# A change to a kernel

A Trainium2 kernel in Tile for eight cores. Each change is traced through the code before it is run; then its result is given, and at the end why.

## The inputs

From the reference program:

~~~python
D_MODEL = 1024
BATCH = 1
SEQ = 512
DEPTH = 1
EPS = 1e-6
GLA_HEADS = 4
GLA_DK = 64
GLA_DV = 128
GLA_GATE_RANK = 16
GLA_TAU = 16.0
GLA_CHUNK = 64
DSA_HEADS = 8
DSA_Q_RANK = 256
DSA_KV_RANK = 128
DSA_HEAD_DIM = 64
DSA_V_DIM = 64
IDX_HEADS = 8
IDX_DIM = 32
DSA_TOPK_MAX = 256
Q_BLOCK = 128
MLSTM_HEADS = 4
MLSTM_DQK = 64
MLSTM_DV = 128
MLSTM_CONV = 4
MLSTM_CHUNK = 64
N_EXPERTS = 64
TOP_K = 6
N_GROUPS = 8
TOPK_GROUPS = 4
EXPERT_FF = 256
SHARED_FF = 256
ROUTED_SCALE = 2.5
TOKEN_BLOCK = 128
GLA_QK = GLA_HEADS * GLA_DK
GLA_V = GLA_HEADS * GLA_DV
DSA_V = DSA_HEADS * DSA_V_DIM
MLSTM_QK = MLSTM_HEADS * MLSTM_DQK
MLSTM_V = MLSTM_HEADS * MLSTM_DV
IN_SIZES = (GLA_QK, GLA_QK, GLA_V, GLA_V, GLA_GATE_RANK,
            DSA_Q_RANK, DSA_KV_RANK, IDX_DIM, IDX_HEADS,
            MLSTM_QK, MLSTM_QK, MLSTM_V, MLSTM_HEADS, MLSTM_HEADS, MLSTM_V,
            3 * D_MODEL)
N_IN = sum(IN_SIZES)
kernel_name = 'hybrid_gla_dsa_mlstm_moe'
~~~

The reference program's inputs, by name, type and shape, before any split over the cores:

~~~text
x: bfloat16 [1, 512, 1024]
c: bfloat16 [1, 1024]
ada_w: bfloat16 [1, 1024, 6144]
ada_b: bfloat16 [1, 6144]
norm_mix: bfloat16 [1, 1024]
norm_ffn: bfloat16 [1, 1024]
w_in: bfloat16 [1, 1024, 6592]
gla_w_a2: bfloat16 [1, 16, 256]
gla_b_a: bfloat16 [1, 256]
gla_norm: bfloat16 [1, 512]
dsa_norm_q: bfloat16 [1, 256]
dsa_norm_kv: bfloat16 [1, 128]
dsa_w_uq: bfloat16 [1, 256, 8, 64]
dsa_w_uk: bfloat16 [1, 128, 8, 64]
dsa_w_uv: bfloat16 [1, 128, 8, 64]
dsa_w_qi: bfloat16 [1, 256, 8, 32]
mlstm_conv: bfloat16 [1, 4, 512]
mlstm_b_i: bfloat16 [1, 4]
mlstm_b_f: bfloat16 [1, 4]
mlstm_norm: bfloat16 [1, 512]
w_up_a: bfloat16 [1, 512, 1024]
w_up_b: bfloat16 [1, 512, 1024]
w_up_c: bfloat16 [1, 512, 1024]
w_o: bfloat16 [1, 1024, 1024]
router_w: bfloat16 [1, 1024, 64]
router_bias: bfloat16 [1, 64]
exp_w_gate: bfloat16 [1, 64, 1024, 256]
exp_w_up: bfloat16 [1, 64, 1024, 256]
exp_w_down: bfloat16 [1, 64, 256, 1024]
sh_w_gate: bfloat16 [1, 1024, 256]
sh_w_up: bfloat16 [1, 1024, 256]
sh_w_down: bfloat16 [1, 256, 1024]
norm_final: bfloat16 [1024]
~~~

## The kernel

This version passes the check below. Parts that the changes do not touch are left out, as marked.

~~~python
import ml_dtypes
import numpy as np
import concourse.bass as bass
import concourse.tile as tile
from concourse import mybir
F32 = mybir.dt.float32
BF = mybir.dt.bfloat16
F16 = mybir.dt.float16
I32 = mybir.dt.int32
ALU = mybir.AluOpType
ACT = mybir.ActivationFunctionType
AX = mybir.AxisListType
GROUPS = [list(range(8))]
NEG = -1.0e30
EPS = 1e-6
_DBG = None
def input_shard_spec():
    all8 = ("core_a", "core_b", "hbm")
# ... lines 19 to 27 stand in the diff
    cols = {}
    cols["ident"] = np.eye(128)
    cols["fold"] = (p[:, None] % 64 == p[None, :] % 64).astype(float)
    cols["off10"] = ((p[:, None] < 64) & (p[None, :] == p[:, None] + 64)).astype(float)
    lm = np.zeros((128, 7, 64))
    s = np.arange(64)[:, None]
    t = np.arange(64)[None, :]
    lm[:64, 0] = s == t
    for l in range(1, 7):
        b = 1 << l
        lm[:64, l] = (s // b == t // b) & (s % b < b // 2) & (t % b >= b // 2)
    cols["lmask"] = lm.reshape(128, 448)
    b4 = np.zeros((128, 4))
    b4[:4] = np.eye(4)
    cols["b4"] = b4
    cols["jm"] = (p[:, None] // 64 == np.arange(2)[None, :]).astype(float)
    hs = np.zeros((128, 2, 128))
# ... lines 45 to 47 left out
    cols["hsel"] = hs.reshape(128, 256)
    ca = np.zeros((128, 64))
    ca[:64] = np.where(s <= t, 0.0, NEG)
    cols["caus"] = ca
    sl = np.zeros((128, 4, 2, 64))
# ... lines 53 to 58 left out
    for k, v in cols.items():
        off[k] = (n, v.shape[1])
        n += v.shape[1]
        parts.append(v)
    return np.concatenate(parts, axis=1).astype(np.float32), off, sl[:2].reshape(2, 512)
def _core_table():
    p = np.arange(128)
    rows = []
    poss = []
    off = {}
    for r in range(8):
        cols = {}
        j = np.arange(256)[None, :]
        tt = (p % 64)[:, None]
        sidx = (p // 64)[:, None] * 256 + j
        cols["cmask"] = np.where(sidx <= 64 * r + tt, 0.0, NEG)
        rel = np.arange(512) - 64 * r
        poss.append(np.stack([rel // 16, rel % 16]))
        R = np.arange(8)
        tri = ((R[None, :] > R[:, None]) & (R[None, :] < r)).astype(float)
        cols["tri"] = np.broadcast_to(tri.reshape(1, 64), (128, 64))
# ... lines 80 to 86 stand in the diff
            off[k] = (n, v.shape[1])
            n += v.shape[1]
            parts.append(v)
        rows.append(np.concatenate(parts, axis=1))
    return np.stack(rows).astype(np.float32), off, np.stack(poss)
def kernel(tc, ins, outs):
    nc = tc.nc
    V, S, G, T = nc.vector, nc.scalar, nc.gpsimd, nc.tensor
    Q = nc.sync
    out = outs[0]
    ctab_np, coff, slope_np = _const_table()
    ptab_np, poff, pos_np = _core_table()
    ctab_d = nc.inline_tensor(ctab_np, name="ctab")
    ptab_d = nc.inline_tensor(ptab_np, name="ptab")
    fh_np = np.zeros((128, 2, 128))
    pp_ = np.arange(128)
    for s_ in range(2):
        fh_np[:, s_] = (pp_[:, None] // 64 == s_) & (pp_[:, None] % 64 == pp_[None, :] % 64)
    fh_d = nc.inline_tensor(fh_np.reshape(128, 256).astype(ml_dtypes.bfloat16), name="fhd")
# ... lines 106 to 111 stand in the diff
    from contextlib import ExitStack
    outer = ExitStack()
    with outer:
        P = outer.enter_context(tc.tile_pool(name="persist", bufs=1))
        PS = outer.enter_context(tc.tile_pool(name="psum", bufs=2, space=bass.MemoryType.PSUM))
        PJ = outer.enter_context(tc.tile_pool(name="psumj", bufs=2, space=bass.MemoryType.PSUM))
        PD = outer.enter_context(tc.tile_pool(name="psumd", bufs=4, space=bass.MemoryType.PSUM))
        def ps(dt=F32):
            n = 512 if dt == F32 else 1024
            return PS.tile([128, n], dt, tag="ps", name="ps")
        def pj2(dt=F32):
            return PJ.tile([128, 512], dt, tag="pj", name="pj")
        def pq4(dt=F32):
            n = 512 if dt == F32 else 1024
            return PD.tile([128, n], dt, tag="pd", name="pd")
        def dbg(name, ap):
            if _DBG is not None:
# ... lines 129 to 134 stand in the diff
            return SC.tile(shape, dt, tag="s2k", name=name)
        def allgather(*pairs):
            with tc.collective(replica_groups=GROUPS, shared_outs=[d for d, _ in pairs], sems=1) as c:
                (recv,) = c.sems
                inc = 0
                for d, s_ in pairs:
                    inc += c.remote_dma_broadcast_einops(d, s_, remote_sem=recv, repeat="R p f -> S p R f")
                c.wait_inc(recv, inc, acquire=[d for d, _ in pairs])
        def alltoall(dst, src_, pat):
            with tc.collective(replica_groups=GROUPS, shared_outs=[dst], sems=1) as c:
                (recv,) = c.sems
                inc = c.remote_dma_broadcast_einops(dst, src_, remote_sem=recv, rearrange=pat)
                c.wait_inc(recv, inc, acquire=[dst])
        ms = ExitStack()
        ET = mybir.EngineType
        ms.enter_context(tc.manual_schedule(engines={ET.PE, ET.Activation, ET.DVE, ET.SP, ET.Pool}))
        rows1 = M_.tile([22, 128], BF, name="rows1")
        identb = P.tile([128, 128], BF, name="identb")
        xn = M_.tile([67, 1024], BF, name="xn")
        xb = W("x")[0].rearrange("(b r) d -> b r d", b=8)
        Q.dma_start(identb[:], idb_d[:])
        S.dma_start(rows1[0:8, :], W("c")[0].rearrange("(a b) -> a b", b=128))
        S.dma_start(rows1[8:14, :], W("ada_b")[0].rearrange("(a b) -> a b", b=128))
        S.dma_start(rows1[14:22, :], W("norm_mix")[0].rearrange("(a b) -> a b", b=128))
        Q.dma_start(xn[0:64, :], xb[bass.ds(pid, 1), :, :].rearrange("o r d -> (o r) d"))
        adaw = []
        def adachunk(i):
            t_ = WS.tile([128, 8, 520], BF, tag="w", name="adaw")
            Q.dma_start(t_[:, :, 0:384], W("ada_w")[0].rearrange("(k p) n -> p k n", p=128)[:, :, i * 384:i * 384 + 384])
            adaw.append(t_)
        adachunk(0)
        adachunk(1)
        Q.dma_start(xn[64:67, :], xb[bass.ds((pid + 7) % 8, 1), 61:64, :].rearrange("o r d -> (o r) d"))
        win = W("w_in")[0].rearrange("(k p) n -> p k n", p=128)
        def wchunk(c0, c1, after=None):
            t_ = WS.tile([128, 8, 520], BF, tag="w", name="wch")
            if after is not None:
                S.copy(t_[0:1, 0, 0:1], after)
            Q.dma_start(t_[:, :, 0:c1 - c0], win[:, :, c0:c1])
            return t_
# ... lines 175 to 180 left out
        for k, c in rsrc:
            a = W(k)
# ... lines 183 to 192 left out
        G.dma_start(bif[:, 0:1], W("mlstm_b_i").rearrange("o h -> h o"))
        G.dma_start(bif[:, 1:2], W("mlstm_b_f").rearrange("o h -> h o"))
        G.dma_start(wa2[:], W("gla_w_a2")[0])
        G.dma_start(convw[:], W("mlstm_conv")[0].rearrange("k (a b) -> (k a) b", b=128))
        ctab = P.tile([128, ctab_np.shape[1]], F32, name="ctab")
        ptab = P.tile([128, ptab_np.shape[2]], F32, name="ptab")
# ... lines 199 to 205 left out
            o, w = coff[k]
            return ctab[:, o:o + w]
        def pc_(k):
            o, w = poff[k]
            return ptab[:, o:o + w]
        ident = cc_("ident")
        onest = P.tile([128, 128], F32, name="onest")
        G.memset(onest[:], 1.0)
        ones = onest[:]
        z = M_.tile([128, 3, 64], F32, name="z")
        G.memset(z[:, 2, :], 0.0)
        STM = M_.tile([128, 260], F32, name="STM")
# ... lines 218 to 224 stand in the diff
            with nc.named_scope("fl." + key):
                for _ in range(FILL.get(key, 0)):
                    T.matmul(t_[:, c0:c0 + 128], identb[:], identb[:], start=True, stop=True)
        def rsqrt(pool, name, src_, w, parts=128, scale=None, eps=EPS):
            va = pool.tile([parts, w], F32, name=name + "_var")
            r = pool.tile([parts, w], F32, name=name + "_r")
            t_ = pool.tile([parts, w], F32, name=name + "_t")
            if scale is None:
                V.tensor_scalar(va[:], src_, eps, None, op0=ALU.add)
            else:
                V.tensor_scalar(va[:], src_, scale, eps, op0=ALU.mult, op1=ALU.add)
            V.tensor_single_scalar(r[:].bitcast(I32), va[:].bitcast(I32), 1, op=ALU.logical_shift_right)
            V.tensor_scalar(r[:].bitcast(I32), r[:].bitcast(I32), -1.0, float(0x5F3759DF), op0=ALU.mult, op1=ALU.add)
            for _ in range(2):
                V.tensor_tensor(t_[:], r[:], r[:], op=ALU.mult)
                V.scalar_tensor_tensor(t_[:], t_[:], -0.5, va[:], op0=ALU.mult, op1=ALU.mult)
                V.scalar_tensor_tensor(r[:], t_[:], 1.5, r[:], op0=ALU.add, op1=ALU.mult)
# ... lines 242 to 244 left out
        pvt = ps(BF)
        T.transpose(pvt[:, 0:22], rows1[:], identb[0:22, 0:22])
        vec1 = P.tile([128, 22], F32, name="vec1")
        V.tensor_copy(vec1[:], pvt[:, 0:22])
        cst = M_.tile([128, 8], F32, name="cst")
        S.activation(cst[:], vec1[:, 0:8], ACT.Tanh, scale=0.5)
        S.activation(sqx[:], xn[:], ACT.Square, accum_out=ssq[:])
# ... lines 252 to 255 left out
        pmod = ps()
        fl("mod0", pmod, 128)
        for m in range(6):
            if m == 3:
                fl("mod1", pmod, 128)
# ... lines 261 to 264 left out
        V.tensor_reduce(mod_own[:], pmod[:, 0:12].rearrange("p (m two) -> p m two", two=2), axis=AX.X, op=ALU.add)
        V.scalar_tensor_tensor(mod_own[:], mod_own[:], 0.5, vec1[:, 8:14], op0=ALU.mult, op1=ALU.add)
        V.tensor_copy(wqi[0:1, 0, 0:1], mod_own[0:1, 0:1])
        Q.dma_start(wqi[:], W("dsa_w_qi")[0].rearrange("(k p) h d -> p k (h d)", p=128))
        Q.dma_start(wsm[:, :, 0:16], win[:, :, 1536:1552])
        Q.dma_start(wsm[:, :, 16:24], win[:, :, 3000:3008])
        Q.dma_start(ctab[:], ctab_d[:])
        mod = P.tile([128, 8, 6], F32, name="mod")
# ... lines 273 to 277 left out
        V.tensor_scalar(dg[:, 0, :], identb[0:67, 0:67], r1[:], None, op0=ALU.mult)
        V.scalar_tensor_tensor(dg[:, 1, :], identb[0:67, 0:67], r1[:], dg[:, 0, :], op0=ALU.mult, op1=ALU.subtract)
        pxr = [pq4(), pq4()]
        def pxs(k):
            return pxr[k // 4][:, (k % 4) * 67:(k % 4) * 67 + 67]
        fl("xT", pxr[1])
# ... lines 284 to 287 left out
        V.tensor_copy(kdup[:], w0[:, :, 384:416].unsqueeze(2).to_broadcast([128, 8, 4, 32]))
        wqd = M_.tile([128, 2, 8, 4, 32], BF, name="wqd", tag="a4")
        A1 = P.tile([128, 8], F32, name="A1")
# ... lines 291 to 294 left out
        for k in range(4):
            V.tensor_scalar(h[:, k, :], pxs(k), A1[:, k:k + 1], sh1[:, k:k + 1], op0=ALU.mult, op1=ALU.add)
            S.activation(h[:, k + 4, :], pxs(k + 4), ACT.Identity, scale=A1[:, k + 4:k + 5], bias=sh1[:, k + 4:k + 5])
        for hf in range(2):
            sl_ = slice(4 * hf, 4 * hf + 4)
            S.copy(HL[:, sl_, 0, :], h[:, sl_, 0:64])
# ... lines 301 to 303 left out
        pvt2 = ps(BF)
        T.transpose(pvt2[:, 0:NR], rows[0:NR, :], identb[0:NR, 0:NR])
        vec = P.tile([128, 64], F32, name="vec")
        S.copy(vec[:, 0:NR], pvt2[:, 0:NR])
        for k in range(2):
            V.tensor_copy(wqd[:, k], wqi[:, k, :].rearrange("p (h d) -> p h d", d=32).unsqueeze(2).to_broadcast([128, 8, 4, 32]))
# ... lines 310 to 316 left out
        def projA(wt, offs):
            pp = pj2()
# ... lines 319 to 321 left out
        def projF(wt):
            pp = pj2()
# ... lines 324 to 327 left out
        def projN(dst, wt):
            pp = pj2()
# ... lines 330 to 332 left out
            S.copy(dst, pp[0:64, :])
            S.copy(lo_[:], pp[64:128, :])
# ... lines 335 to 337 left out
        pk = pq4()
        fl("kk", pk, 128)
        accT(pk[:, 0:64], lambda k: kdup[:, k, :, :].rearrange("p a b -> p (a b)"))
        KKb = M_.tile([128, 64], BF, name="KKb")
        S.copy(KKb[:], pk[:, 0:64])
        for o in (32, 96):
            V.tensor_tensor(KKb[o:o + 32, :], pk[o:o + 32, 0:64], KKb[o:o + 32, :], op=ALU.subtract)
        KX = M_.tile([128, 8, 64], BF, name="KX")
        allgather((KX[:], KKb[:]))
        pj = pq4()
        for i in range(2):
            accT(pj[:, i * 64:i * 64 + 64], lambda k, i=i: w0[:, k, i * 128:i * 128 + 128])
        c3h = M_.tile([128, 3, 64], BF, name="c3h")
        c3l = M_.tile([128, 3, 64], BF, name="c3l")
        for i in range(2):
            S.activation(c3h[:, i, :], pj[:, i * 64:i * 64 + 64], ACT.Copy, scale=vec[:, i:i + 1])
            V.scalar_tensor_tensor(c3l[:, i, :], pj[:, i * 64:i * 64 + 64], vec[:, i:i + 1], c3h[:, i, :], op0=ALU.mult, op1=ALU.subtract)
        pw = ps()
        accT(pw[:, 64:128], lambda k: w0[:, k, 256:384])
        pqi = pq4()
        fl("qi", pqi)
# ... lines 359 to 367 left out
        S.copy(Qb[:], pqi[:])
# ... lines 369 to 371 left out
        for j in range(2):
            S.copy(wix[64 * j:64 * j + 64, :], pwv[0:64, :, j])
        w5 = wchunk(2488, 3000, Qb[0:1, 0:1])
        Q.dma_start(ptab[:], ptab_d[:][bass.ds(pid, 1), :, :].rearrange("o p n -> (o p) n"))
        ww = [wchunk(0, 512)]
        ckr = M_.tile([128, 64], F32, name="ckr")
        S.copy(ckr[:], pw[:, 64:128])
        S.copy(HH[:, :, 0, :], h[:, :, 64:67])
        V.tensor_tensor(HH[:, :, 1, :], h[:, :, 64:67], HH[:, :, 0, :], op=ALU.subtract)
        sq3 = M_.tile([128, 3, 64], F32, name="sq3")
        S.activation(sq3[:, 0:2, :], v4(pj[:, 0:128]), ACT.Square, scale=1.0 / 16)
        S.activation(sq3[:, 2, :], ckr[:], ACT.Square, scale=128.0 ** -0.5)
# ... lines 384 to 423 left out
        cum = M_.tile([128, 3, 64], F32, name="cum")
# ... lines 425 to 482 left out
        def g_topk():
# ... lines 484 to 502 left out
            eq = scr([128, 256], F32, "eq")
# ... lines 504 to 559 left out
        def g_att():
# ... lines 561 to 581 left out
            for g in range(4):
                pl = pls[g]
                V.tensor_reduce(sx[:, g, 0:1], pl[:], axis=AX.X, op=ALU.max, negate=True)
                pb = M_.tile([128, 512], F16, name="pb", bufs=4)
# ... lines 586 to 595 left out
            for st in range(4):
                pt_ = pts[st // 2]
                of = (st % 2) * 512
# ... lines 599 to 630 left out
        def g_proj():
            cw = M_.tile([128, 4, 4], F32, name="cw")
            pcw = PJ.tile([128, 1024], BF, tag="pj", name="pcw")
# ... lines 634 to 693 left out
            for c in range(6):
# ... lines 695 to 698 left out
                else:
                    nm = ("w_up_c", "w_up_a", "w_up_b")[c - 3]
                    t_ = WS.tile([128, 4, 1024], BF, tag="w", name=nm)
# ... lines 702 to 716 left out
        def g_ml():
            pa = ps()
# ... lines 719 to 750 left out
        def g_gla():
# ... lines 752 to 754 left out
            pt = ps()
# ... lines 756 to 764 left out
        def g_glai():
            for l in range(1, 7):
                b = 1 << l
                nb = 128 // b
# ... lines 769 to 789 left out
            for i in range(2):
                for j in range(2):
# ... lines 792 to 796 left out
                    sm = scr([64, 7, 64], F32, "sm")
# ... lines 798 to 805 left out
        def g_cml():
            STMA = o["STMA"]
            tri = pc_("tri").rearrange("p (a b) -> p a b", b=8)
            mt = M_.tile([4, 8, 8], F32, name="mt")
# ... lines 810 to 834 left out
            S.copy(wM[:], pwm[:, 0:16].rearrange("p (a b) -> p a b", b=8))
# ... lines 836 to 838 left out
            V.tensor_reduce(nst[:], nt[:], axis=AX.X, op=ALU.add)
            pd_ = M_.tile([128, 7, 2, 128], F32, name="pd1", tag="pd")
            G.tensor_tensor(pd_[:], STMA[:, 0:7, 0:256].rearrange("p r (i n) -> p r i n", i=2),
                            wM[:].rearrange("p i r -> p r i")[:, 0:7, :].unsqueeze(3).to_broadcast([128, 7, 2, 128]), op=ALU.mult)
            yield
            V.tensor_reduce(SS[:, 1, :, :].rearrange("p i n -> p (i n)"), pd_[:].rearrange("p r i n -> p (i n) r"), axis=AX.X, op=ALU.add)
            yield
        def g_cgl():
            STGA = o["STGA"]
            SS = o["SS"]
            tri = pc_("tri").rearrange("p (a b) -> p a b", b=8)
            tg = M_.tile([128, 2, 8, 8], F32, name="tg")
            for i in range(2):
                V.tensor_tensor(tg[:, i], tri, STGA[:, :, 256 + i].unsqueeze(1).to_broadcast([128, 8, 8]), op=ALU.mult)
                V.tensor_reduce(wG[:, i, :], tg[:, i], axis=AX.X, op=ALU.add)
            S.activation(wG[:], wG[:], ACT.Exp)
            yield
            V.tensor_tensor(wG[:], wG[:], pc_("ind").unsqueeze(1).to_broadcast([128, 2, 8]), op=ALU.mult)
            pd_ = M_.tile([128, 7, 2, 128], F32, name="pd0", tag="pd")
            G.tensor_tensor(pd_[:], STGA[:, 0:7, 0:256].rearrange("p r (i n) -> p r i n", i=2),
                            wG[:].rearrange("p i r -> p r i")[:, 0:7, :].unsqueeze(3).to_broadcast([128, 7, 2, 128]), op=ALU.mult)
            yield
            V.tensor_reduce(SS[:, 0, :, :].rearrange("p i n -> p (i n)"), pd_[:].rearrange("p r i n -> p (i n) r"), axis=AX.X, op=ALU.add)
            yield
        def head_out(key, name, pnum, gg, add_den):
            sqn = M_.tile([128, 256], F32, name=name + "_sq")
            S.activation(sqn[:], pnum[:, 0:256], ACT.Square, scale=128.0 ** -0.5)
            yield
            pst = ps()
            fl(key + "st", pst, 128)
# ... lines 869 to 871 left out
            if add_den is None:
# ... lines 873 to 881 left out
            pR = ps()
            fl(key + "R", pR)
# ... lines 884 to 889 left out
            S.copy(hl_[:, :, 0, :], v4(tt_[:]))
# ... lines 891 to 893 left out
        def g_mout():
            rexp, qcm, kcT, aw = o["rexp"], o["qcm"], o["kcT"], o["aw"]
            pb1 = ps()
            fl("O1", pb1)
# ... lines 898 to 901 left out
            V.tensor_tensor(Wm[:], aw[:, 0, :].unsqueeze(2).to_broadcast([64, 4, 64]),
                            pb1[0:64, 0:256].rearrange("p (h t) -> p h t", t=64), op=ALU.subtract)
            V.scalar_tensor_tensor(Wm[:], Wm[:], 0.0, cc_("caus")[0:64, :].unsqueeze(1).to_broadcast([64, 4, 64]),
# ... lines 905 to 907 left out
            psc = ps()
            fl("O2", psc)
# ... lines 910 to 922 left out
            pnum = pq4()
            fl("O3", pnum)
# ... lines 925 to 927 left out
            pden = ps()
# ... lines 929 to 938 left out
        def g_gout():
            po = pq4()
            fl("o1", po)
# ... lines 942 to 948 left out
        def g_up():
            for bi, (nm, key, gsec) in enumerate((("w_up_c", "ochl", 2), ("w_up_a", "oahl", 0))):
                wt = o[nm]
                hl_ = o[key]
                for hf in range(2):
                    pu = pj2()
                    fl("U%d" % (1 + 2 * bi + hf), pu)
                    sl_ = slice(4 * hf, 4 * hf + 4)
                    for i in range(4):
                        m = hf * 4 + i
                        for k in range(4):
                            for hl in range(2):
                                T.matmul(pu[:, i * 64:i * 64 + 64], wt[:, k, m * 128:m * 128 + 128], hl_[:, k, hl, :],
                                         start=(k == 0 and hl == 0), stop=(k == 3 and hl == 1))
                    dst = mix[:, sl_, :] if bi == 0 else scr([128, 4, 64], F32, "mxt")[:]
                    V.scalar_tensor_tensor(dst, o["gat"][:, 8 * gsec + 4 * hf:8 * gsec + 4 * hf + 4, :], 1.0, v4(pu[:, 0:256]),
# ... lines 965 to 968 left out
        xT = P.tile([128, 8, 64], F32, name="xT")
        g1h = P.tile([128, 8], F32, name="g1h")
        A2 = P.tile([128, 8], F32, name="A2")
        def g_misc():
            pxt = ps()
            for k in range(8):
                T.matmul(pxt[:, k * 64:k * 64 + 64], xn[0:64, k * 128:k * 128 + 128], identb[0:64, 0:64], start=True, stop=True)
            S.copy(xT[:], v4(pxt[:]))
# ... lines 977 to 980 left out
        gens = dict(T=g_topk(), Z=g_log(), K=g_kv(), L=g_lat(), A=g_att(), P=g_proj(), M=g_ml(), G=g_gla(), I=g_glai(),
                    m=g_cml(), g=g_cgl(), O=g_mout(), o=g_gout(), U=g_up(), X=g_misc())
        def emit(seq):
            for ch in seq.split():
                nrep = 1
                if ch[0].isdigit():
                    nrep, ch = int(ch[:-1]), ch[-1]
                for _ in range(nrep):
                    next(gens[ch])
        emit("K Z T T Z T T T P T T L Z T T P Z T M I T T P M I L G T P M L T M T A G T A T G T P m A A A P A I P A m I A g m g A O I P g O A I P I O O O o o O P o P o O o P U U U U X")
        wos = []
        for hf in range(2):
# ... lines 993 to 1014 stand in the diff
            pu = pq4()
            fl("ub%d" % hf, pu)
            sl_ = slice(4 * hf, 4 * hf + 4)
            for i in range(4):
                m = hf * 4 + i
                for k in range(4):
                    for hl in range(2):
                        T.matmul(pu[:, i * 64:i * 64 + 64], wt[:, k, m * 128:m * 128 + 128], obhl[:, k, hl, :],
                                 start=(k == 0 and hl == 0), stop=(k == 3 and hl == 1))
            yb = scr([128, 4, 64], F32, "yb")
            V.scalar_tensor_tensor(yb[:], gat[:, 8 + 4 * hf:12 + 4 * hf, :], 1.0, v4(pu[:, 0:256]), op0=ALU.add, op1=ALU.mult)
            V.tensor_tensor(mix[:, sl_, :], mix[:, sl_, :], yb[:], op=ALU.add)
            S.copy(mixhl[:, sl_, 0, :], mix[:, sl_, :])
            V.tensor_tensor(mixhl[:, sl_, 1, :], mix[:, sl_, :], mixhl[:, sl_, 0, :], op=ALU.subtract)
        x2 = P.tile([128, 8, 64], F32, name="x2")
        sq2 = scr([128, 8, 64], F32, "sq2")
        xa = scr([128, 8, 64], F32, "xa")
        pr2 = ps()
        pus = []
        for hf in range(2):
            pu = pq4()
            fl("wo%d" % hf, pu)
            pus.append(pu)
            for i in range(4):
                for k in range(8):
                    for hl in range(2):
                        T.matmul(pu[:, i * 64:i * 64 + 64], wos[hf][:, k, i * 128:i * 128 + 128], mixhl[:, k, hl, :],
                                 start=(k == 0 and hl == 0), stop=(k == 7 and hl == 1))
        for hf in range(2):
            sl_ = slice(4 * hf, 4 * hf + 4)
            pu = pus[hf]
            for m in range(4 * hf, 4 * hf + 4):
                V.scalar_tensor_tensor(x2[:, m, :], pu[:, (m % 4) * 64:(m % 4) * 64 + 64], g1h[:, m:m + 1], xT[:, m, :], op0=ALU.mult, op1=ALU.add)
            S.activation(sq2[:, sl_, :], x2[:, sl_, :], ACT.Square)
            if hf == 0:
                fl("rr0", pr2, 128)
            for m in range(4 * hf, 4 * hf + 4):
                T.matmul(pr2[:, 0:64], ones, sq2[:, m, :], start=(m == 0), stop=(m == 7))
            V.tensor_tensor(xa[:, sl_, :], x2[:, sl_, :], A2[:, sl_].unsqueeze(2).to_broadcast([128, 4, 64]), op=ALU.mult)
# ... lines 1054 to 1060 stand in the diff
            for k in range(4 * hf, 4 * hf + 4):
                if hf == 0:
                    S.activation(h2h[:, k, :], xa[:, k, :], ACT.Identity, bias=sh2[:, k:k + 1])
                else:
                    V.tensor_scalar(h2h[:, k, :], xa[:, k, :], sh2[:, k:k + 1], None, op0=ALU.add)
        H2 = P.tile([128, 8, 8, 64], BF, name="H2")
# ... lines 1067 to 1128 stand in the diff
            V.tensor_copy(ghi[:], pgt[:, 0:64])
# ... lines 1130 to 1184 stand in the diff
        ysq = X.tile([128, 8, 64], F32, name="ysq")
        pss = pj2()
        pts = [PJ.tile([128, 512], F32, tag="pj", name="ptr")]
        pieces = [(0, 2), (2, 4), (4, 6), (6, 7), (7, 8)]
        YRs = []
        def down(a, b):
# ... lines 1191 to 1200 stand in the diff
            YRs.append(YR)
        def reduce_(i):
            a, b = pieces[i]
            n_ = (b - a) * 64
            pr = ps()
            for r in range(8):
                T.matmul(pr[:, 0:n_], identb[:], YRs[i][:, r, :, :].rearrange("p a t -> p (a t)"), start=(r == 0), stop=(r == 7))
            for d in range(a, b):
                V.scalar_tensor_tensor(yt[:, d, :], pr[:, (d - a) * 64:(d - a) * 64 + 64], g2[:, d:d + 1], xb2[:, d, :],
                                       op0=ALU.mult, op1=ALU.add)
            S.activation(ysq[:, a:b, :], yt[:, a:b, :], ACT.Square)
            for d in range(a, b):
                if d == 4:
                    pts.append(pq4())
# ... lines 1215 to 1223 left out
        r3 = rsqrt(X, "r3", pss[0:64, 0:1], 1, 64, 1.0 / 1024)
        outv = out[0].rearrange("(r t) d -> t r d", t=64)
        for hf in range(2):
            if hf:
                V.tensor_scalar(on[:, 512:1024], pts[1][0:64, :], r3[:], None, op0=ALU.mult)
            else:
                S.activation(on[:, 0:512], pts[0][0:64, :], ACT.Copy, scale=r3[:])
        allgather((OA[:], on[:]))
        nc.sync.dma_start(outv, OA[:])
        ms.close()
        x_stack.close()
~~~

## The check

Each version is built for the chip and then run in the instruction-level simulator with its race detector on. The run must end, and the outputs must be finite and agree with the reference within bounds. A version can fail by a data race, a semaphore race, a deadlock, NaN or inf, wrong values, a read of memory that it has not written, or a refusal by the build. The simulator fills memory that was never written with NaN and refuses most reads of bytes that still belong to an earlier tile. Tile gives a tile its slot at its first write; tiles of one tag take their slots in the order in which the code first writes them, while other ready work may be reordered; a deadlock over slots is found when the kernel is built. The race detector takes semaphore waits and drains, with what follows from them, as order. Queue order serves between TensorE's matmuls and transposes, except in the row-tile case below; on another engine it does not order a compute instruction's write after an earlier compute instruction's read, whatever the distance. It also counts as data races, when nothing orders them, two engines on one PSUM bank and 32-partition quadrant, reads included; two matmuls from different row tiles of one tiling mode into one bank and quadrant; and two Pool instructions in which different Q7 cores both read or both write the same 16 partitions, the cores being counted from each operand's start partition. A wait on an engine's compute instruction covers its earlier compute instructions. Most reads of SBUF or PSUM bytes last written under another tensor's name are refused, padding included.

## Change 1, to the kernel above

~~~diff
--- before.py
+++ after.py
@@ -19,9 +19,6 @@
     return {
         "ada_w": (None, None, all8),
         "ada_b": (None, all8),
-        "exp_w_gate": (None, all8, None, None),
-        "exp_w_up": (None, all8, None, None),
-        "exp_w_down": (None, all8, None, None),
     }
 def _const_table():
     p = np.arange(128)
@@ -80,7 +77,7 @@
         cols["ind"] = np.broadcast_to((R < r).astype(float)[None], (128, 8))
         cols["negm"] = np.broadcast_to(np.where(R < r, 0.0, NEG)[None], (128, 8))
         cols["halo"] = np.full((128, 1), float(r > 0))
-        cols["selE"] = ((p % 64)[:, None] == 8 * r + R[None, :]).astype(float)
+        cols["selE"] = ((p % 64)[:, None] == r + 8 * R[None, :]).astype(float)
         n = 0
         parts = []
         for k, v in cols.items():
@@ -106,6 +103,16 @@
     idb_d = nc.inline_tensor(np.eye(128).astype(ml_dtypes.bfloat16), name="idb")
     slope_d = nc.inline_tensor(slope_np.astype(ml_dtypes.bfloat16), name="slope")
     pos_d = nc.inline_tensor(pos_np.astype(ml_dtypes.bfloat16), name="posd")
+    mt_np = np.zeros((128, 28), np.float32)
+    mt_np[:, 0:8] = pp_[:, None] + 1 + 128 * np.arange(8)[None, :]
+    mt_np[:, 8:16] = np.arange(8)[None, :]
+    mt_np[:, 16:20] = 128 * np.arange(4)[None, :]
+    mt_np[:6, 20:26] = np.arange(6)[:, None] < np.arange(6)[None, :]
+    mt_np[:6, 26] = np.arange(6)
+    mt_np[:6, 27] = 1.0
+    mt_d = nc.inline_tensor(mt_np, name="mtab")
+    tok_d = nc.inline_tensor(np.arange(512).reshape(1, 512).astype(np.float16), name="tokd")
+    h2d = nc.dram_tensor("h2d", [512, 1024], BF)
     pid = nc.sync.partition_id()
     def W(name):
         return ins[name]
@@ -129,6 +136,7 @@
                 _DBG(nc, name, ap)
         wst_stack = ExitStack()
         WS = outer.enter_context(tc.tile_pool(name="wstream", bufs=4))
+        L_ = outer.enter_context(tc.tile_pool(name="late", bufs=1))
         M_ = wst_stack.enter_context(tc.tile_pool(name="mixer", bufs=1))
         SC = wst_stack.enter_context(tc.tile_pool(name="scratch", bufs=4))
         def scr(shape, dt, name):
@@ -218,7 +226,7 @@
         G.memset(STM[:, 258:260], 0.0)
         E = M_.tile([128, 7, 2, 64], F32, name="E")
         G.memset(E[:, 0, :, :], 0.0)
-        identh = M_.tile([128, 128], F16, name="identh")
+        identh = P.tile([128, 128], F16, name="identh")
         G.tensor_copy(identh[:], identb[:])
         FILL = {}
         def fl(key, t_, c0=0):
@@ -993,22 +1001,23 @@
             wo = WS.tile([128, 8, 512], BF, tag="w", name="wo")
             Q.dma_start(wo[:], W("w_o")[0].rearrange("(k p) n -> p k n", p=128)[:, :, hf * 512:hf * 512 + 512])
             wos.append(wo)
-        rw = M_.tile([128, 8, 64], BF, name="rw")
+        rw = L_.tile([128, 8, 64], BF, name="rw")
         Q.dma_start(rw[:], W("router_w")[0].rearrange("(k p) n -> p k n", p=128))
-        rbb = M_.tile([64, 64], BF, name="rbb")
+        rbb = L_.tile([64, 64], BF, name="rbb")
         Q.dma_start(rbb[:], W("router_bias")[0:1, :].broadcast_to([64, 64]))
-        shgu = M_.tile([128, 8, 512], BF, name="shgu", tag="stma")
-        Q.dma_start(shgu[:, :, 0:256], W("sh_w_gate")[0].rearrange("(k p) n -> p k n", p=128))
-        Q.dma_start(shgu[:, :, 256:512], W("sh_w_up")[0].rearrange("(k p) n -> p k n", p=128))
-        shd = M_.tile([128, 2, 1024], BF, name="shd", tag="a4")
-        Q.dma_start(shd[:], W("sh_w_down")[0].rearrange("(k p) n -> p k n", p=128))
+        mt = L_.tile([128, 28], F32, name="mt")
+        Q.dma_start(mt[:], mt_d[:])
+        wgs = W("exp_w_gate")[0].rearrange("(i c) (k p) n -> c i p k n", c=8, p=128)
+        wus = W("exp_w_up")[0].rearrange("(i c) (k p) n -> c i p k n", c=8, p=128)
+        wds = W("exp_w_down")[0].rearrange("(i c) (k p) n -> c i p k n", c=8, p=128)
+        def mine(src_, i):
+            return src_[bass.ds(pid, 1), i, :, :, :].rearrange("o p k n -> p (o k) n")
         ews = []
-        def eload_(e):
+        for i in range(2):
             t_ = WS.tile([128, 8, 520], BF, tag="w", name="ewt")
-            Q.dma_start(t_[:, :, 0:256], W("exp_w_gate")[0, e].rearrange("(k p) n -> p k n", p=128))
-            Q.dma_start(t_[:, :, 256:512], W("exp_w_up")[0, e].rearrange("(k p) n -> p k n", p=128))
+            Q.dma_start(t_[:, :, 0:256], mine(wgs, i))
+            Q.dma_start(t_[:, :, 256:512], mine(wus, i))
             ews.append(t_)
-        eload_(0)
         wt, obhl, gat = o["w_up_b"], o["obhl"], o["gat"]
         mixhl = M_.tile([128, 8, 2, 64], BF, name="mixhl", tag="hl2")
         for hf in range(2):
@@ -1054,7 +1063,7 @@
         dbg("x2", x2[:].rearrange("p a b -> p (a b)"))
         r2 = rsqrt(M_, "r2", pr2[:, 0:64], 64, 128, 1.0 / 1024)
         h2h = P.tile([128, 8, 64], BF, name="h2h")
-        h2l = M_.tile([128, 8, 64], BF, name="h2l")
+        h2l = L_.tile([128, 8, 64], BF, name="h2l")
         for hf in range(2):
             sl_ = slice(4 * hf, 4 * hf + 4)
             V.tensor_tensor(xa[:, sl_, :], xa[:, sl_, :], r2[:].unsqueeze(1).to_broadcast([128, 4, 64]), op=ALU.mult)
@@ -1067,62 +1076,74 @@
         allgather((H2[:].rearrange("p r k t -> p r (k t)"), h2h[:].rearrange("p k t -> p (k t)")))
         for k in range(8):
             V.scalar_tensor_tensor(h2l[:, k, :], xa[:, k, :], sh2[:, k:k + 1], h2h[:, k, :], op0=ALU.add, op1=ALU.subtract)
-        def eload(e, after=None):
-            t_ = WS.tile([128, 8, 520], BF, tag="w", name="ewt")
-            if after is not None:
-                V.tensor_copy(t_[0:1, 0, 0:1], after)
-            Q.dma_start(t_[:, :, 0:256], W("exp_w_gate")[0, e].rearrange("(k p) n -> p k n", p=128))
-            Q.dma_start(t_[:, :, 256:512], W("exp_w_up")[0, e].rearrange("(k p) n -> p k n", p=128))
-            ews.append(t_)
-        eload(1, h2l[0:1, 7, 0:1])
-        eload(2)
+        ptk = ps(BF)
+        for k in range(8):
+            T.transpose(ptk[0:64, k * 128:k * 128 + 128], h2h[:, k, :], identb[:])
+        hts_ = WS.tile([128, 8, 520], BF, tag="w", name="hts")
+        hts = hts_[0:64, 0:2, 0:512]
+        S.copy(hts, ptk[0:64, :].rearrange("p (a b) -> p a b", a=2))
+        with tc.collective(replica_groups=GROUPS, shared_outs=[h2d[:]], sems=1) as c:
+            (recv,) = c.sems
+            inc = c.remote_dma_broadcast_einops(h2d[:].rearrange("(r t) (a b) -> r t a b", t=64, a=2), hts, remote_sem=recv,
+                                                repeat="R t a b -> S R t a b")
+            c.wait_inc(recv, inc, acquire=[h2d[:]])
+        wst_stack.close()
+        x_stack = ExitStack()
+        X2 = x_stack.enter_context(tc.tile_pool(name="moe", bufs=1, reuse_waits="tile"))
+        b_stack = ExitStack()
+        X = b_stack.enter_context(tc.tile_pool(name="blocks", bufs=1, reuse_waits="tile"))
+        shgu = WS.tile([128, 8, 520], BF, tag="w", name="shgu")
+        EW = X.tile([128, 6, 8, 512], BF, name="EW")
+        WD = X.tile([128, 6, 2, 1024], BF, name="WD")
+        wdd = X2.tile([128, 2, 2, 1024], BF, name="wdd")
+        shd = X.tile([128, 2, 1024], BF, name="shd")
+        tokio = X.tile([128, 512], F16, name="tokio")
+        V.tensor_copy(EW[0:1, 0, 0, 0:1], h2l[0:1, 7, 0:1])
+        for i in range(6):
+            Q.dma_start(EW[:, i, :, 0:256], mine(wgs, i + 2))
+            Q.dma_start(EW[:, i, :, 256:512], mine(wus, i + 2))
+            if i == 1:
+                Q.dma_start(tokio[:], tok_d[:].broadcast_to([128, 512]))
+                Q.dma_start(shgu[:, :, 0:256], W("sh_w_gate")[0].rearrange("(k p) n -> p k n", p=128))
+                Q.dma_start(shgu[:, :, 256:512], W("sh_w_up")[0].rearrange("(k p) n -> p k n", p=128))
+                Q.dma_start(shd[:], W("sh_w_down")[0].rearrange("(k p) n -> p k n", p=128))
+        for i in range(6):
+            Q.dma_start(WD[:, i, :, :], mine(wds, i + 2))
+        for i in range(2):
+            Q.dma_start(wdd[:, i, :, :], mine(wds, i))
         prt = ps()
-        fl("rt", prt, 128)
         for k in range(8):
             for i, hsrc in enumerate((h2h, h2l)):
                 T.matmul(prt[0:64, 0:64], hsrc[:, k, :], rw[:, k, :], start=(k == 0 and i == 0), stop=(k == 7 and i == 1))
-        sc_ = M_.tile([64, 64], F32, name="sc_")
+        sc_ = L_.tile([64, 64], F32, name="sc_")
         S.activation(sc_[:], prt[0:64, 0:64], ACT.Exp, scale=-1.0)
         V.tensor_scalar(sc_[:], sc_[:], 1.0, None, op0=ALU.add)
         V.reciprocal(sc_[:], sc_[:])
-        sel = M_.tile([64, 64], F32, name="sel")
+        sel = L_.tile([64, 64], F32, name="sel")
         V.tensor_tensor(sel[:], sc_[:], rbb[:], op=ALU.add)
-        g8 = M_.tile([64, 8, 8], F32, name="g8")
+        g8 = L_.tile([64, 8, 8], F32, name="g8")
         for g in range(8):
             V.max(g8[:, g, :], sel[:, 8 * g:8 * g + 8])
-        gsc = M_.tile([64, 24], F32, name="gsc")
+        gsc = L_.tile([64, 24], F32, name="gsc")
         V.tensor_tensor(gsc[:, 0:8], g8[:, :, 0], g8[:, :, 1], op=ALU.add)
         V.max(gsc[:, 8:16], gsc[:, 0:8])
         V.tensor_scalar(gsc[:, 16:24], gsc[:, 0:8], gsc[:, 11:12], None, op0=ALU.is_ge)
         V.tensor_scalar(gsc[:, 16:24], gsc[:, 16:24], -NEG, NEG, op0=ALU.mult, op1=ALU.add)
         V.tensor_tensor(sel[:].rearrange("p (g e) -> p g e", e=8), sel[:].rearrange("p (g e) -> p g e", e=8),
                         gsc[:, 16:24].unsqueeze(2).to_broadcast([64, 8, 8]), op=ALU.add)
-        t8 = M_.tile([64, 16], F32, name="t8")
+        t8 = L_.tile([64, 16], F32, name="t8")
         V.max(t8[:, 0:8], sel[:])
-        gtd = M_.tile([64, 2, 64], F32, name="gtd")
+        gtd = L_.tile([64, 2, 64], F32, name="gtd")
         gts = gtd[:, 0, :]
         V.scalar_tensor_tensor(gts, sel[:], t8[:, 5:6], sc_[:], op0=ALU.is_ge, op1=ALU.mult, accum_out=t8[:, 8:9])
         V.reciprocal(t8[:, 9:10], t8[:, 8:9])
         V.tensor_scalar(gts, gts, t8[:, 9:10], 2.5, op0=ALU.mult, op1=ALU.mult)
         dbg("gts", gts)
         V.tensor_copy(gtd[:, 1, :], gts)
-        psh = pj2()
-        fl("sh", psh, 256)
-        for m in range(4):
-            for k in range(8):
-                T.matmul(psh[:, m * 64:m * 64 + 64], shgu[:, k, m * 128:m * 128 + 128], h2h[:, k, :],
-                         start=(k == 0), stop=(k == 7))
-        shs = P.tile([128, 128], F32, name="shs")
-        S.activation(shs[:], psh[:, 0:128], ACT.Tanh, scale=0.5)
-        shg = P.tile([128, 256], F32, name="shg")
-        S.copy(shg[:], psh[:, 0:256])
-        G.tensor_scalar(shs[:], shs[:], 0.5, 0.5, op0=ALU.mult, op1=ALU.add)
-        G.tensor_tensor(shs[:], shs[:], shg[:, 0:128], op=ALU.mult)
-        sha = P.tile([128, 2, 64], BF, name="sha")
-        G.tensor_tensor(sha[:].rearrange("p a t -> p (a t)"), shs[:], shg[:, 128:256], op=ALU.mult)
         gsend = P.tile([128, 64], BF, name="gsend")
         ghi = P.tile([128, 64], BF, name="ghi")
         GT = P.tile([128, 8, 64], BF, name="GT")
+        GTf = GT[:].rearrange("p r t -> p (r t)")
         def gate_exchange():
             pgt = ps()
             T.transpose(pgt[:, 0:64], gtd[:].rearrange("p a e -> p (a e)"), ident[0:64, 0:64])
@@ -1130,55 +1151,217 @@
             V.tensor_copy(gsend[0:64, :], ghi[0:64, :])
             V.tensor_tensor(gsend[64:128, :], pgt[64:128, 0:64], ghi[64:128, :], op=ALU.subtract)
             allgather((GT[:], gsend[:]))
-        X = None
-        x_stack = ExitStack()
+        AT = X2.tile([128, 2, 2, 512], BF, name="AT")
         sgs = {}
-        def ffn(e, f):
+        def ffn(e, f, part):
             wt_ = ews[e]
-            pg = pq4()
-            pu = pq4()
-            for k in range(8):
-                T.matmul(pg[:], wt_[:, k, f * 128:f * 128 + 128], H2[:, :, k, :], start=(k == 0), stop=(k == 7))
-            for k in range(8):
-                T.matmul(pu[:], wt_[:, k, 256 + f * 128:256 + f * 128 + 128], H2[:, :, k, :], start=(k == 0), stop=(k == 7))
-            sg = P.tile([128, 512], F32, name="sg", tag="sg", bufs=4)
-            S.activation(sg[:], pg[:], ACT.Silu)
-            V.tensor_tensor(sg[:], sg[:], pu[:], op=ALU.mult)
-            sgs[e, f] = sg
+            if part == 0:
+                pg = pq4()
+                for k in range(8):
+                    T.matmul(pg[:], wt_[:, k, f * 128:f * 128 + 128], H2[:, :, k, :], start=(k == 0), stop=(k == 7))
+                sg = X.tile([128, 512], F32, name="sg", tag="sg", bufs=3)
+                S.activation(sg[:], pg[:], ACT.Silu)
+                sgs[e, f] = sg
+            else:
+                pu = pq4()
+                for k in range(8):
+                    T.matmul(pu[:], wt_[:, k, 256 + f * 128:256 + f * 128 + 128], H2[:, :, k, :], start=(k == 0), stop=(k == 7))
+                V.tensor_tensor(sgs[e, f][:], sgs[e, f][:], pu[:], op=ALU.mult)
+        selb = X.tile([128, 2, 128], BF, name="selb")
+        G.tensor_copy(selb[:], pc_("selE")[:, 0:2].unsqueeze(2).to_broadcast([128, 2, 128]))
+        selS = X.tile([128, 6], BF, name="selS")
+        G.tensor_copy(selS[:], pc_("selE")[:, 2:8])
         def gating(e):
-            pgb = ps()
-            T.matmul(pgb[:], selb[:, e, :], GT[:].rearrange("p r t -> p (r t)"), start=True, stop=True)
+            pgb = pj2()
+            T.matmul(pgb[:], selb[:, e, :], GTf, start=True, stop=True)
             for f in range(2):
                 V.tensor_tensor(AT[:, e, f, :], sgs.pop((e, f))[:], pgb[:], op=ALU.mult)
-        ffn(0, 0)
-        ffn(0, 1)
+        QG = X.tile([6, 2, 512], F16, name="QG")
+        msk = X.tile([6, 512], F32, name="msk")
+        cum = X.tile([6, 512], F32, name="cum")
+        sm = X.tile([6, 16], F32, name="sm")
+        eq = X.tile([6, 8], F32, name="eq")
+        eqh = X.tile([6, 8], F16, name="eqh")
+        eqb = X.tile([6, 8, 128], F16, name="eqb")
+        ei = X.tile([1, 9], I32, name="ei")
+        GI = X2.tile([128, 8, 512], BF, name="GI")
+        YB = X2.tile([128, 8, 1024], BF, name="YB")
+        nblk, base = sm[:, 4:5], sm[:, 5:6]
+        def count():
+            pgo = ps()
+            T.matmul(pgo[0:6, :], selS[:], GTf, start=True, stop=True)
+            V.tensor_single_scalar(msk[:], pgo[0:6, :], 0.0, op=ALU.is_gt)
+            S.copy(QG[:, 1, :], pgo[0:6, :])
+            V.tensor_tensor_scan(cum[:], msk[:], msk[:], 0.0, op0=ALU.add, op1=ALU.max)
+            V.tensor_scalar(sm[:, 0:4], mt[0:6, 16:20], cum[:, 511:512], None, op0=ALU.is_lt)
+            V.tensor_reduce(nblk, sm[:, 0:4], axis=AX.X, op=ALU.add)
+        def place():
+            pb = ps()
+            T.matmul(pb[0:6, 0:1], mt[0:6, 20:26], nblk, start=True, stop=True)
+            V.tensor_copy(base, pb[0:6, 0:1])
+            V.tensor_scalar(sm[:, 6:7], base, 128.0, None, op0=ALU.mult)
+            V.scalar_tensor_tensor(QG[:, 0, :], cum[:], sm[:, 6:7], msk[:], op0=ALU.add, op1=ALU.mult)
+            V.tensor_tensor(sm[:, 7:8], base, nblk, op=ALU.add)
+            V.tensor_scalar(sm[:, 8:16], mt[0:6, 8:16], base, None, op0=ALU.is_ge)
+            V.scalar_tensor_tensor(eq[:], mt[0:6, 8:16], sm[:, 7:8], sm[:, 8:16], op0=ALU.is_lt, op1=ALU.mult)
+            V.tensor_copy(eqb[:], eq[:].unsqueeze(2).to_broadcast([6, 8, 128]))
+        def which():
+            pe = ps()
+            T.matmul(pe[0:1, 0:8], mt[0:6, 26:27], eq[:], start=True, stop=True)
+            T.matmul(pe[0:1, 8:9], mt[0:6, 27:28], nblk, start=True, stop=True)
+            V.tensor_copy(ei[:], pe[0:1, 0:9])
+        xgs = {}
+        def spread(b):
+            pbc = ps()
+            T.matmul(pbc[:], eqb[:, b, :], QG[:, 0, :], start=True, stop=True)
+            pgc = ps()
+            T.matmul(pgc[:], eqb[:, b, :], QG[:, 1, :], start=True, stop=True)
+            junk = X.tile([128, 512], F16, name="junk", tag="junk", bufs=1)
+            idf = X.tile([128, 1], F32, name="idf", tag="idf", bufs=2)
+            idi = X.tile([128, 1], I32, name="idi", tag="idi", bufs=8)
+            V.scalar_tensor_tensor(junk[:], pbc[:], mt[:, b:b + 1], tokio[:], op0=ALU.is_equal, op1=ALU.mult, accum_out=idf[:])
+            V.tensor_copy(idi[:], idf[:])
+            gbc = X.tile([128, 512], F16, name="gbc", tag="gbc", bufs=2)
+            S.copy(gbc[:], pgc[:])
+            V.scalar_tensor_tensor(GI[:, b, :], pbc[:], mt[:, b:b + 1], gbc[:], op0=ALU.is_equal, op1=ALU.mult)
+            xg = X.tile([128, 1024], BF, name="xg", tag="xg", bufs=3)
+            G.indirect_dma_start(xg[:], None, h2d[:], bass.IndirectOffsetOnAxis(ap=idi[:], axis=0))
+            xgs[b] = xg
+        st = {}
+        WHY = "position of one of the six experts, a sum over a one-hot column"
+        def stA(b):
+            pxt = PJ.tile([128, 1024], BF, tag="pj", name="pxt")
+            xg = xgs.pop(b)
+            for k in range(8):
+                T.transpose(pxt[:, k * 128:k * 128 + 128], xg[:, k * 128:k * 128 + 128], identb[:])
+            xt = X.tile([128, 1024], BF, name="xt", tag="xt", bufs=2)
+            S.copy(xt[:, 0:512], pxt[:, 0:512])
+            V.tensor_copy(xt[:, 512:1024], pxt[:, 512:1024])
+            st["x", b] = xt
+        def stB(b):
+            e = nc.values_load(ei[0:1, b:b + 1], engines=[ET.PE], min_val=0, max_val=5, skip_runtime_bounds_check_because=WHY)
+            st["e", b] = e
+            xt = st.pop(("x", b))
+            pa = pq4()
+            for k in range(8):
+                T.matmul(pa[:], xt[:, k * 128:k * 128 + 128], EW[:, bass.ds(e, 1), k, :].rearrange("p o n -> p (o n)"),
+                         start=(k == 0), stop=(k == 7))
+            act(b, pa, None)
+        def act(b, pa, gate):
+            sg = X.tile([128, 256], F32, name="sgb", tag="sgb", bufs=2)
+            S.activation(sg[:], pa[:, 0:256], ACT.Silu)
+            ab = X.tile([128, 256], BF, name="ab", tag="ab", bufs=2)
+            if gate is None:
+                V.tensor_tensor(ab[:], sg[:], pa[:, 256:512], op=ALU.mult)
+            else:
+                V.scalar_tensor_tensor(ab[:], sg[:], gate, pa[:, 256:512], op0=ALU.mult, op1=ALU.mult)
+            st["a", b] = ab
+        def stC(b):
+            ab = st.pop(("a", b))
+            pt = ps(BF)
+            for f in range(2):
+                T.transpose(pt[:, f * 128:f * 128 + 128], ab[:, f * 128:f * 128 + 128], identb[:])
+            at = X.tile([128, 256], BF, name="at", tag="at", bufs=2)
+            V.tensor_copy(at[:], pt[:, 0:256])
+            st["t", b] = at
+        def stD(b):
+            at = st.pop(("t", b))
+            e = st.pop(("e", b))
+            for hf in range(2):
+                py = pq4()
+                for f in range(2):
+                    T.matmul(py[:], at[:, f * 128:f * 128 + 128],
+                             WD[:, bass.ds(e, 1), f, hf * 512:hf * 512 + 512].rearrange("p o n -> p (o n)"),
+                             start=(f == 0), stop=(f == 1))
+                if hf:
+                    V.tensor_copy(YB[:, b, 512:1024], py[:])
+                else:
+                    S.copy(YB[:, b, 0:512], py[:])
+        def crowded():
+            gtk = X.tile([128, 4, 6], F32, name="gtk")
+            V.memset(GI[:].rearrange("p b t -> p (b t)"), 0.0)
+            for j in range(4):
+                pk = ps()
+                T.matmul(pk[:, 0:6], QG[:, 1, j * 128:j * 128 + 128], identh[0:6, 0:6], start=True, stop=True)
+                V.tensor_copy(gtk[:, j, :], pk[:, 0:6])
+                V.tensor_copy(GI[:, j, j * 128:j * 128 + 128], identb[:])
+            for j in range(4):
+                pys = [pj2(), pj2()]
+                xt = X.tile([128, 1024], BF, name="xt", tag="xt", bufs=2)
+                V.tensor_copy(xt[:].rearrange("p (k r t) -> p k r t", k=8, r=2), H2[:, 2 * j:2 * j + 2, :, :].rearrange("p r k t -> p k r t"))
+                for e in range(6):
+                    pa = pq4()
+                    for k in range(8):
+                        T.matmul(pa[:], xt[:, k * 128:k * 128 + 128], EW[:, e, k, :], start=(k == 0), stop=(k == 7))
+                    act(e, pa, gtk[:, j, e:e + 1])
+                    stC(e)
+                    at = st.pop(("t", e))
+                    for hf in range(2):
+                        for f in range(2):
+                            T.matmul(pys[hf][:], at[:, f * 128:f * 128 + 128], WD[:, e, f, hf * 512:hf * 512 + 512],
+                                     start=(e == 0 and f == 0), stop=(e == 5 and f == 1))
+                for hf in range(2):
+                    S.copy(YB[:, j, hf * 512:hf * 512 + 512], pys[hf][:])
+        ffn(0, 0, 0)
+        ffn(0, 0, 1)
         gate_exchange()
-        eload(3)
+        ffn(0, 1, 0)
+        ffn(0, 1, 1)
+        ffn(1, 0, 0)
+        count()
+        ffn(1, 0, 1)
+        place()
+        ffn(1, 1, 0)
+        which()
+        spread(0)
+        ffn(1, 1, 1)
+        spread(1)
+        psh = pj2()
+        for m in range(4):
+            for k in range(8):
+                T.matmul(psh[:, m * 64:m * 64 + 64], shgu[:, k, m * 128:m * 128 + 128], h2h[:, k, :],
+                         start=(k == 0), stop=(k == 7))
+        shs = X.tile([128, 128], F32, name="shs")
+        S.activation(shs[:], psh[:, 0:128], ACT.Silu)
+        sha = X.tile([128, 2, 64], BF, name="sha")
+        V.tensor_tensor(sha[:].rearrange("p a t -> p (a t)"), shs[:], psh[:, 128:256], op=ALU.mult)
+        spread(2)
+        gating(0)
+        spread(3)
+        gating(1)
         psd = pj2()
         for m in range(8):
             for k in range(2):
                 T.matmul(psd[:, m * 64:m * 64 + 64], shd[:, k, m * 128:m * 128 + 128], sha[:, k, :], start=(k == 0), stop=(k == 1))
-        wst_stack.close()
-        X = x_stack.enter_context(tc.tile_pool(name="moe", bufs=1))
-        AT = X.tile([128, 8, 2, 512], BF, name="AT")
-        wds = X.tile([128, 8, 2, 1024], BF, name="wds")
-        selb = X.tile([128, 8, 128], BF, name="selb")
-        G.tensor_copy(selb[:], pc_("selE").unsqueeze(2).to_broadcast([128, 8, 128]))
-        xb2 = X.tile([128, 8, 64], F32, name="xb2")
+        xb2 = X2.tile([128, 8, 64], F32, name="xb2")
         for m in range(8):
             V.scalar_tensor_tensor(xb2[:, m, :], psd[:, m * 64:m * 64 + 64], g2[:, m:m + 1], x2[:, m, :], op0=ALU.mult, op1=ALU.add)
+        stA(0)
+        spread(4)
+        stA(1)
+        stB(0)
+        spread(5)
+        for b in range(1, 8):
+            if b + 1 < 8:
+                stA(b + 1)
+            stB(b)
+            if b + 5 < 8:
+                spread(b + 5)
+            stC(b - 1)
+            if b > 1:
+                stD(b - 2)
+        stC(7)
+        stD(6)
+        stD(7)
+        nb = nc.values_load(ei[0:1, 8:9], engines=[ET.PE, ET.Activation, ET.DVE], min_val=0, max_val=24,
+                            skip_runtime_bounds_check_because="six experts of at most four blocks each")
+        with tc.If(nb > 8):
+            crowded()
+        b_stack.close()
+        X = x_stack.enter_context(tc.tile_pool(name="tail", bufs=1, reuse_waits="tile"))
         nfd = X.tile([128, 8, 128], F32, name="nfd")
         for m in range(8):
             G.tensor_scalar(nfd[:, m, :], ident, vv("norm_final")[:, m:m + 1], None, op0=ALU.mult)
-        for e in range(1, 8):
-            for f in range(2):
-                ffn(e, f)
-            gating(e - 1)
-            if e + 3 < 8:
-                eload(e + 3)
-            for ee in range(2 * e - 2, min(2 * e, 8)):
-                Q.dma_start(wds[:, ee, :, :], W("exp_w_down")[0, ee].rearrange("(k p) n -> p k n", p=128))
-        gating(7)
         on = X.tile([64, 1024], BF, name="on")
         OA = X.tile([64, 8, 1024], BF, name="OA")
         yt = X.tile([128, 8, 64], F32, name="yt")
@@ -1191,10 +1374,12 @@
             Y = X.tile([128, b - a, 512], BF, name="Y", tag="Y%d" % (b - a), bufs=2)
             for d in range(a, b):
                 py = pq4()
-                for e in range(8):
+                for e in range(2):
                     for f in range(2):
-                        T.matmul(py[:], wds[:, e, f, d * 128:d * 128 + 128], AT[:, e, f, :],
-                                 start=(e == 0 and f == 0), stop=(e == 7 and f == 1))
+                        T.matmul(py[:], wdd[:, e, f, d * 128:d * 128 + 128], AT[:, e, f, :],
+                                 start=(e == 0 and f == 0), stop=False)
+                for b_ in range(8):
+                    T.matmul(py[:], YB[:, b_, d * 128:d * 128 + 128], GI[:, b_, :], start=False, stop=(b_ == 7))
                 S.copy(Y[:, d - a, :], py[:])
             YR = X.tile([128, 8, b - a, 64], BF, name="YR", tag="YR%d" % (b - a), bufs=2)
             alltoall(YR[:], Y[:].rearrange("p a (s t) -> p a s t", t=64), "R p a S t -> S p R a t")
~~~

### Trace

1. The hunks in order.
   - Input spec: the three expert weight entries go, and `selE` becomes `r + 8 * R`.
   - New inline tables `mt_d` and `tok_d`, and a DRAM tensor `h2d` [512,1024].
   - Pool `late` (`L_`) opens, and `identh` moves to `P`.
   - Prologue: `rw`, `rbb` and `mt` go to `L_`; two `ewt` tiles (tag `w`, four slots) load through `mine`.
   - `h2l` goes to `L_`.
   - `hts` (tag `w`) is broadcast into `h2d`. `wst_stack` closes early; pools `moe` and `blocks` open, with `EW`, `WD`, `wdd`, `shd` and `tokio`; `shgu` is tag `w`.
   - Router tiles go to `L_`.
   - `ffn` splits into two parts; `sg` goes from `P` with `bufs=4` to `X` with `bufs=3`.
   - New `count`, `place`, `which`, `spread`, `stA` to `stD`, `crowded`, and an `If`.
   - `down` sums two dense experts and eight gathered blocks.

2. Expert numbering. `"(i c) (k p) n -> c i p k n"` with c=8 gives expert 8i+c, and core r takes c=r. `selE` picks r+8R. `selb` takes R=0,1, which matches `ews` i=0,1; `selS` takes R=2..7, which matches `EW` with i+2. The numbering agrees, and `wdd` and `WD` follow it.

3. Tag `w`. The first writes after `w_up_b` are `wo`, `wo`, `ewt`, `ewt`, `hts`, `shgu`. Does the second `ewt`, the fourth tile after `w_up_b`, wait on a reader that comes later in the code? It does, but only SP waits. The `w_up_b` matmuls need `obhl` and already-issued weights, nothing behind that DMA on SP. `hts` takes the first `wo` slot, whose matmuls precede it in the code. No cycle here.

4. `h2d` layout. The transposes place token t of `h2h[:, k, :]` at column k*128+p. The destination `"(r t) (a b)"` puts it in row 64r+t. `GT` flattens as r*64+t and `tokio` holds 0..511, so a gathered row is the right token. `acquire=[h2d[:]]` names the bytes the gather reads.

5. Slot arithmetic. `cum` is max(state+msk, msk), an inclusive count. `base` is the sum of `nblk` over earlier experts, and `QG[:, 0, :]` is cum+128*base on chosen tokens, at most 1024 in eight blocks, exact in F16. It is compared with p+1+128b. For b=0, p=0 the value is 1, the first token of the first expert. An empty slot gives index 0 and a zero `GI` column. Values agree.

6. Space while `blocks` is open, in bytes per partition. `X` is about 112,480 (`EW` 49,152, `WD` 24,576, `sg` 6,144, `xg` 6,144, the rest small). `moe` is 38,912, tag `w` 33,280, and `late` about 3,744: 188,416 together. The printed `P` tiles come to about 22,300. That is about 210,700 against about 208 KiB. Nothing printed exceeds the limit.

7. Tag `xg`, three slots. `spread(3)` gathers into the slot of block 0, whose reader is `stA(0)`, later in the code. Does that stall close a cycle? Only Pool waits at the gather. The PE, DVE and ACT instructions between `spread(3)` and `stA(0)` (`gating(1)`, `psd`, `xb2`) need nothing from Pool that is queued behind it: `selb` and `selS` were written earlier. `idi` has eight slots. This one closes.

8. Tag `sg`, three slots. The allocations are made in part 0: `sg = X.tile([128, 512], F32, name="sg", tag="sg", bufs=3)`, then `S.activation(sg[:], pg[:], ACT.Silu)`. The sequence is
   - `ffn(0, 0, 0)`: tile (0,0), slot 0;
   - `ffn(0, 1, 0)`: tile (0,1), slot 1;
   - `ffn(1, 0, 0)`: tile (1,0), slot 2;
   - `ffn(1, 1, 0)`: tile (1,1), which needs a released slot.

   When is (0,0) last read? In `gating(0)`: `V.tensor_tensor(AT[:, e, f, :], sgs.pop((e, f))[:], pgb[:], op=ALU.mult)`. The call `gating(0)` stands after `which()`, `spread(0)`, `ffn(1, 1, 1)`, `spread(1)`, the shared expert and `spread(2)`. So the fourth Silu on ACT waits for a DVE instruction of `gating(0)`.

9. Can DVE reach `gating(0)` while ACT stands at that Silu? The kernel opens `tc.manual_schedule(engines={ET.PE, ET.Activation, ET.DVE, ET.SP, ET.Pool})`, and `ms.close()` comes at the end, so these engines follow the code's order. The Trainium skill's PSUM page states that the ScalarE and VectorE queues are strict FIFO.

   DVE first meets `spread(0)`: `V.scalar_tensor_tensor(GI[:, b, :], ..., gbc[:], ...)` needs `S.copy(gbc[:], pgc[:])`, an ACT instruction behind the blocked Silu. Then `ffn(1, 1, 1)` has `V.tensor_tensor(sgs[e, f][:], sgs[e, f][:], pu[:], ...)`, which reads tile (1,1) itself, the tile whose slot is awaited. Both stand on DVE ahead of `gating(0)`.

   The cycle is: Silu of (1,1) waits for the release of (0,0); that waits for `gating(0)` on DVE; that stands behind the `GI` write and the multiply on (1,1); those wait for ACT, held at the Silu.

10. Does anything release a slot earlier? (0,1) and (1,0) are read by `gating(0)` and `gating(1)`, later still. The old loop called `gating(e - 1)` right after two `ffn` calls of the next expert, with four live tiles at most and `bufs=4`. The new order also keeps four alive, with three slots. If the scheduler could move `gating(0)` forward the cycle might open, but the manual order covers PE and DVE both, so its matmul and its multiply stay in place.

11. The rest, briefly. `crowded` holds two `pj` tiles per j and frees them by the `S.copy` before the next j. In `which`, two single `start=True` matmuls use disjoint columns of one bank, so clearing bits leaves the first result. PSUM operands of DVE instructions are one per instruction in `spread` and `act`.

12. Weighing. The space sum is near the limit but not shown to pass it. The `sg` cycle is certain under the fixed engine order and is met when slots are given, at the build. The forecast is a deadlock over the `sg` slots, with the fourth Silu waiting for `gating(0)`.

Verdict before the run: it deadlocks (chance of passing: 8 in 100).

### Result

The version deadlocked.

~~~text
concourse.bass_interp.DeadlockException: Deadlock detected!
Tile sg_2373 (needed by I-2374, InstActivation from kernel.py::1163) is waiting for a slot of tag 'sg' (without tag= or offset=, a tile's tag is its name) of pool 'blocks' (bufs=3); all of that tag's slots are held by sg_2285, sg_2315, sg_2336.
Tile ps_2405 (needed by I-2406, InstMatmult from kernel.py::1216) is waiting for a slot of tag 'ps' (without tag= or offset=, a tile's tag is its name) of pool 'psum' (bufs=2); all of that tag's slots are held by ps_2379, ps_2381.
If the tiles on a line above must be live at the same time, raise bufs= for their tag or give some of them another tag.
Core 0, ins I-2389, InstTensorCopy from kernel.py::1225 deadlocked waiting for instruction I-2374, InstActivation from kernel.py::1163 to start in instruction I-2389
Core 0, ins I-2390, InstTensorScalarPtr from kernel.py::1226 deadlocked waiting for instruction I-2389, InstTensorCopy from kernel.py::1225 to complete in instruction I-2390
Core 0, ins I-2404, InstTensorTensor from kernel.py::1169 deadlocked waiting for instruction I-2374, InstActivation from kernel.py::1163 to complete in instruction I-2404
Core 0, ins I-2404, InstTensorTensor from kernel.py::1169 deadlocked waiting for instruction I-2390, InstTensorScalarPtr from kernel.py::1226 to start in instruction I-2404
Core 0, ins I-2408, InstMatmult from kernel.py::1218 deadlocked waiting for instruction I-2406, InstMatmult from kernel.py::1216 to start in instruction I-2408
Core 0, ins I-2412, InstTensorScalarPtr from kernel.py::1222 deadlocked waiting for instruction I-2406, InstMatmult from kernel.py::1216 to complete in instruction I-2412
Core 0, ins I-2412, InstTensorScalarPtr from kernel.py::1222 deadlocked waiting for instruction I-2404, InstTensorTensor from kernel.py::1169 to start in instruction I-2412
[cut]
~~~

## Trying a fix

Steps 8 and 9 found it: `sg_2373` is tile (1,1), its Silu is I-2374, and `gating(0)` frees too late. The second line, `ps_2405`, follows from the stalled DVE. A release must precede the fourth Silu; moving `gating(0)` supplies it without more bytes, step 6's space being tight.

~~~diff
--- before.py
+++ after.py
@@ -1312,4 +1312,5 @@
         ffn(1, 0, 1)
         place()
+        gating(0)
         ffn(1, 1, 0)
         which()
@@ -1327,5 +1328,4 @@
         V.tensor_tensor(sha[:].rearrange("p a t -> p (a t)"), shs[:], psh[:, 128:256], op=ALU.mult)
         spread(2)
-        gating(0)
         spread(3)
         gating(1)
~~~

Before the fourth Silu, `gating(0)` now reads (0,0) and (0,1), so two slots come free. It needs `GT`, which `count` already awaits, `selb`, and a `pj` slot whose earlier readers stand ahead of it. No byte is added. The tags `xt`, `ab`, `at` and `xg` recount without a cycle. What remains is untested code that the deadlock hid: the block gather, the register-held expert offsets, the `If` and the reused pool space. Chance of passing: 55 in 100.

The patched version passed the check.

The pass confirms that the moved `gating(0)` opens the cycle; the patch cures the fault for the check, and the patched version was not run on a chip. The fourth Silu now waits for a multiply of `gating(0)` that stands before it in the code. A fourth `sg` slot would cost 2,048 bytes and is untried. "follows from the stalled DVE" leaves out ACT, which also reads a `ps` tile, in `S.copy(gbc[:], pgc[:])`. The pass does not show whether `crowded` ran.

## Why change 1 failed

The rule: under a fixed engine order, a slot must be released by a read that does not stand behind an instruction waiting for the tile that needs the slot. It comes from `manual_schedule` and from `bufs=3` in part 0 of `ffn`. Before the change `bufs=4` matched the four tiles live at most, so no Silu waited for a `gating` later in the code.

On a chip. The build stops while the instructions are being ordered, so no program exists and nothing reaches a chip.

The trace in hindsight. The forecast was right, by the right cause; steps 8 to 10 decided it. Step 9 has one false phrase, "DVE first meets `spread(0)`": `V.tensor_copy(ei[:], pe[0:1, 0:9])` of `which()` comes before it and does not wait for the blocked Silu, so the cycle stands. Step 6: the patched version keeps the same tiles and passed, so the space fits. The waiting `ps_2405` was not foreseen. Step 5 says that an empty slot gives "a zero `GI` column", which is false: slots lie on the partitions of `GI` and tokens along its free dimension, so an empty slot gives a row of zeros, and the values still agree. Step 3 rests partly on left-out lines about the earlier `w` tiles; the pass settles it for the check.

To carry over. When a change splits or reorders the steps that allocate and consume a tag with few slots under a manual engine order, count the tiles live at each allocation and check that the releasing read does not stand behind instructions that wait for the blocked one.
